# A change to a kernel

A Trainium2 kernel in raw Bass. Each change is traced through the code before it is run; then its result is given, and at the end why.

## The inputs

From the reference program:

~~~python
D_MODEL = 1024
BATCH = 1
SEQ = 256
DEPTH = 1
HEAD_DIM = 64
N_HEADS_FOX = 8
N_HEADS_MOBA = 8
FOX_WIDTH = N_HEADS_FOX * HEAD_DIM
MOBA_WIDTH = N_HEADS_MOBA * HEAD_DIM
MIX_WIDTH = FOX_WIDTH + MOBA_WIDTH
IN_WIDTH = 3 * FOX_WIDTH + 3 * MOBA_WIDTH + N_HEADS_FOX
Q_BLOCK = 128
MOBA_BLOCK = 256
MOBA_TOPK = 3
MOBA_Q_CHUNK = 64
NUM_BUCKETS = 32
MAX_DISTANCE = 128
N_EXPERTS = 32
TOP_K = 4
D_EXPERT = D_MODEL
SWIGLU_LIMIT = 7.0
SWIGLU_ALPHA = 1.702
EXPERT_ROW_BLOCK = 128
RMS_EPS = 1e-6
DEPTH_2 = 2
GRID_W = 64
A_HEADS = 8
A_KV_HEADS = 2
A_GROUPS = A_HEADS // A_KV_HEADS
ROPE_THETA = 10000.0
POOL_WINDOWS = (2, 4, 8, 16)
POOL_GROUP = 128
POOL_WIDTH = POOL_GROUP * len(POOL_WINDOWS)
C_HEADS = 8
NA_ROWS = 8
NA_COLS = 16
A_Q = A_HEADS * HEAD_DIM
A_KV = A_KV_HEADS * HEAD_DIM
C_W = C_HEADS * HEAD_DIM
N_BRANCH = 3
BRANCH_WIDTH = 512
IN_WIDTHS = (A_Q, A_KV, A_KV, POOL_WIDTH, C_W, C_W, C_W, N_BRANCH * D_MODEL)
D_IN = sum(IN_WIDTHS)
D_FF = 2816
CONV_W = 3
def setup_inputs(seed=0):
    out = dict(first_inputs(seed))
    for name, value in second_inputs(seed + 1).items():
        if name != "x":
            out[name + "_2"] = value
    return out
def setup_inputs(seed=0):
    import zlib
    import numpy as np
    out = dict(_drawn_inputs(seed))
    spreads = {}
    factors = {'g_post_ffn': 2.857,
     'b_gate_up': 8.0,
     'b_down': 8.0,
     'qk_norm_q_2': 5.612,
     'qk_norm_k_2': 5.384,
     'conv_b_2': 5.023}
    for name, (base, spread) in spreads.items():
        noise = np.random.default_rng([zlib.crc32(name.encode()), seed]).standard_normal(out[name].shape)
        drawn = base * np.exp(spread * noise) if base else spread * noise
        out[name] = jnp.asarray(drawn.astype(out[name].dtype))
    for name, factor in factors.items():
        out[name] = (out[name] * factor).astype(out[name].dtype)
    return out
~~~

## The kernel

This version passes the check below. Parts that the changes do not touch are left out, as marked.

~~~python
import math
import concourse.bass as bass
import numpy as np
from concourse import mybir
from contextlib import ExitStack
F32 = mybir.dt.float32
F32R = mybir.dt.float32r
I32 = mybir.dt.int32
U32 = mybir.dt.uint32
ALU = mybir.AluOpType
ACT = mybir.ActivationFunctionType
AX_X = mybir.AxisListType.X
P = 128
T = 256
TT = T // P
D = 1024
KC = D // P
UNIT = 2048
HEADS, DH = 8, 64
# ... lines 20 to 26 left out
RING = 6
RING_L = 3
HALVES = 2
MOE_UNITS = 12
STAGED = 6
AHEAD_UNTIL = 28
EXPERTS, TOPK = 32, 4
CAP = 64
# ... lines 35 to 40 left out
GRID_W, GRID_H = 64, T // 64
# ... lines 42 to 46 left out
FT = D_FF // P
# ... lines 48 to 51 left out
COLUMNS = 220
# ... lines 53 to 57 left out
def shape_tables():
    parts = {}
# ... lines 60 to 71 left out
    bands = []
# ... lines 73 to 90 left out
    parts["numbers"] = np.tile(np.arange(T), (P, 1))
    parts["fold"] = np.tile(np.eye(EXPERTS), (P // EXPERTS, 1))
# ... lines 93 to 117 left out
def halves_slots():
# ... lines 119 to 122 left out
    slots, owner, holds = {}, {}, {}
    for l in range(LAYERS):
        for u in SPLIT:
            slot = slot_of(l, u)
# ... lines 127 to 137 stand in the diff
        held_by[u] = of_slot[-1] if of_slot else None
        of_slot.append(u)
        turns[u] = len(of_slot)
    return order, slots, turns, held_by
# ... lines 142 to 144 left out
    def bank(self, name):
        if self.at % 8 == self.held:
            self.at += 1
        b = self.at % 8
        self.at += 1
        self.jobs[name] = [b, self.uses[b], 0]
        self.uses[b] += 1
    def tile(self, name):
        self.bank(name)
        self.tiles += 1
        self.jobs[name][2] = self.tiles
# ... lines 156 to 159 left out
    def attention(self, s, after_scores, after=None):
        for tt in range(TT):
# ... lines 162 to 168 left out
IN1 = [f"{n}{i}" for n in ("qa", "ka", "va", "qb", "kb", "vb") for i in range(2)]
# ... lines 170 to 185 left out
def plan_first():
    p = Plan()
    p.tile("cond")
    def ada_units(r, n):
        if f"ada{r}" not in p.jobs:
            p.bank(f"ada{r}")
        for k in range(n):
            p.unit(f"ada{r}")
# ... lines 194 to 211 stand in the diff
    project(IN1[2:6])
    p.attention("a", lambda: project(IN1[6:]))
    def two_modulations():
        ada_units(1, KC)
        ada_units(2, KC // 2)
        p.held = p.jobs["ada2"][0]
        ada_rows(1)
# ... lines 219 to 233 left out
def plan_layer():
# ... lines 235 to 239 left out
    def project_wide(names):
        for n in names:
            parts = [n + part for part in "ab"]
# ... lines 243 to 293 left out
        self.engine, self.semaphore, self.base, self.n = engine, semaphore, 0, 0
# ... lines 295 to 299 left out
        self.before, self.per_turn = (self.base + self.n if i is not None else 0), per_turn
# ... lines 301 to 304 left out
def build(nc, x_in, c_in, w_ada, b_ada, g_pre_mix, g_post_mix, w_in, b_forget, rel_bias, w_out, g_pre_ffn,
# ... lines 306 to 309 left out
    JF, JL = first.jobs, layer.jobs
    N_UNITS, N_TILES = layer.units, layer.tiles
    with ExitStack() as ctx:
        def sb(name, width, dt=F32, parts=P):
            return ctx.enter_context(nc.sbuf_tensor(name, [parts, width], dt))
        def sem(name):
            return ctx.enter_context(nc.semaphore(name))
# ... lines 317 to 323 left out
        with nc.sbuf_tensor("ring_low", [P, MOE_UNITS * UNIT], F32R) as ring_r:
            pass
        ring = sb("ring", MOE_UNITS * UNIT)
        with nc.sbuf_tensor("hT_hi", [P, KC * T], F32R) as hT_hi_t:
            pass
        hT_t = sb("hT", KC * T)
        hT = hT_t[:, :].rearrange("p (k t) -> p k t", k=KC)
# ... lines 331 to 336 stand in the diff
            pass
        with nc.sbuf_tensor("gated_lo_rest", [P, 12 * T], F32R) as gated_lo_rest_t:
            pass
        mixT_t = sb("mixT", 12 * T)
        mixT = mixT_t[:, :].rearrange("p (c t) -> p c t", c=12)
        with nc.sbuf_tensor("qkv_low", [P, 6 * 1024], F32R) as qkv_r:
            pass
        qkv = sb("qkv", 6 * 1024)
        with nc.sbuf_tensor("consts_low", [P, shape_table.shape[1]], F32R) as consts_r:
            pass
        consts = sb("consts", shape_table.shape[1])
        side = sb("side", 2048)
# ... lines 349 to 352 left out
        def const(name, parts=slice(0, P)):
            a, n = table_at[name]
            return consts[parts, a:a + n]
        def scratch(at, n):
            return ring[:, RING * UNIT + at:RING * UNIT + at + n]
        used = [0]
        def little(n):
            a = used[0]
            used[0] += n
            return small[:, a:a + n]
        def by_tile(a):
            return a.rearrange("p (t e) -> p t e", t=TT)
        ident, ones = const("ident"), const("ones")
        causal, bands = by_tile(const("causal")), const("bands").rearrange("p (s g t) -> p s g t", s=TT, g=4)
        eps, meansq, root, rstd, halves = little(1), little(TT), little(TT), little(TT), little(4)
        top, negtop, total, scale = (little(TT * HEADS) for _ in range(4))
# ... lines 369 to 374 left out
        modrows = [probs_t[:, 2048:2560], qkv[:, 0:512], qkv[:, 512:1024]]
        tables = scratch(4096, 4096).rearrange("p (t h k) -> p t h k", t=TT, h=HEADS)
        turned = scratch(8192, HEADS * (T + P)).rearrange("p (h q) -> p h q", h=HEADS)
        gpre_m, gpost_m, gpre_f, gpost_f = (scratch(1024 * i, 1024) for i in range(4))
        gate_m, gain_f, shift_f, gate_f = gpost_m, gpre_f, gpre_m, mixT_t[:, 2048:3072]
        hT1_hi, mix_lo = (gated_lo_rest_t[:, 0:KC * T].rearrange("p (k t) -> p k t", k=KC) for _ in range(2))
        bands_from, bands_n = table_at["bands"]
        hT1_lo = consts_r[:, bands_from:bands_from + bands_n].rearrange("p (k t) -> p k t", k=KC)
# ... lines 383 to 395 stand in the diff
        with nc.sbuf_tensor("pick_low", [P, KC * EXPERTS], F32R) as pick_r:
            pass
        wrt = sb("wrt", KC * EXPERTS)[:, :].rearrange("p (k e) -> p k e", k=KC)
        brt, logits = little(EXPERTS), by_tile(little(TT * EXPERTS))
        best, bestf, gate4 = (by_tile(little(TT * n)) for n in (8, 8, TOPK))
        gsum = little(TT)
        gates_te, chosen, place = (by_tile(little(TT * EXPERTS)) for _ in range(3))
        nblk, ends, starts = (little(1)[0:EXPERTS, :] for _ in range(3))
        blkpos = by_tile(little(TT * (BLOCKS + 1)))
# ... lines 405 to 443 left out
        slots = numbers[:, 0:CAP]
# ... lines 445 to 464 left out
        def gated_lo(c, n=None):
            part, at_ = (low_1, c) if c < FT - 12 else (low_2, c - (FT - 12))
# ... lines 467 to 478 left out
        columns, next_columns = sb("columns", COLUMNS), sb("next_columns", COLUMNS)
# ... lines 480 to 487 left out
        neighbours = nc.dram_tensor("neighbours", (LAYERS, P, TT, HEADS, T), F32, kind="Internal").ap()
        banks = [ctx.enter_context(nc.psum_tensor(f"bank{b}", [P, 512], F32)) for b in range(8)]
        consts_in, bada_in, gpre_in, small_in, x_in_sem = sem("consts_in"), sem("bada_in"), sem("gpre_in"), sem("small_in"), sem("x_in")
        columns_in, forget_in = sem("columns_in"), sem("forget_in")
# ... lines 492 to 498 stand in the diff
        bands_in, pick_ready = sem("bands_in"), sem("pick_ready")
        landed_l = [sem(f"landed_l{s}") for s in range(RING_L)]
        high_done, low_done, hT_high = (sem(n) for n in ("high_done", "low_done", "hT_high"))
        unit_done, tile_done = sem("unit_done"), sem("tile_done")
        unit_done_l, tile_done_l = sem("unit_done_l"), sem("tile_done_l")
        bank_free = [sem(f"bank_free{b}") for b in range(8)]
        bank_free_l = [sem(f"bank_free_l{b}") for b in range(8)]
        dve_own, act_own, pool_own = sem("dve_own"), sem("act_own"), sem("pool_own")
        negmax_ready, exp_done, prob_ready = (sem(n) for n in ("negmax_ready", "exp_done", "prob_ready"))
        squares, means, roots = sem("squares"), sem("means"), sem("roots")
        h_ready, fox_ready, scan_in, log_in = sem("h_ready"), sem("fox_ready"), sem("scan_in"), sem("log_in")
        table_out, rpb_out, table_in, x_mid = sem("table_out"), sem("rpb_out"), sem("table_in"), sem("x_mid")
        gates_in, gates_exp, route_ready = sem("gates_in"), sem("gates_exp"), sem("route_ready")
        bias_in = sem("bias_in")
        moe_used = [sem(f"moe_used{s}") for s in range(MOE_UNITS)]
        sel_ready, gathered, xrow_ready, xg_turned, xg_ready = (sem(n) for n in ("sel_ready", "gathered", "xrow_ready", "xg_turned", "xg_ready"))
        begins_ready, in_slot_ready, slots_filled, slots_ready, sums_clear = (
            sem(n) for n in ("begins_ready", "in_slot_ready", "slots_filled", "slots_ready", "sums_clear"))
        bias_high, bias_ready, y_high = sem("bias_high"), sem("bias_ready"), sem("y_high")
        clamped, sig_ready, act_ready, act_turned, actT_ready = (sem(n) for n in ("clamped", "sig_ready", "act_ready", "act_turned", "actT_ready"))
        y_ready, moe_done, tile_rows = sem("y_ready"), sem("moe_done"), sem("tile_rows")
        layer_in, params_in, gpost_in = sem("layer_in"), sem("params_in"), sem("gpost_in")
        bias_l_in, bias_masked = sem("bias_l_in"), sem("bias_masked")
        mixed_high, mixed_low, summed, low_copied, gated = (
            sem(n) for n in ("mixed_high", "mixed_low", "summed", "low_copied", "gated"))
        merged_sum, merged_high, hT_chunk = sem("merged_sum"), sem("merged_high"), sem("hT_chunk")
        qk_means, rope_ready, branch_ready, gated_ready = sem("qk_means"), sem("rope_ready"), sem("branch_ready"), sem("gated_ready")
        conv_in, conv_ready, gelu_ready = sem("conv_in"), sem("conv_ready"), sem("gelu_ready")
        out_done, cond_in, bdown_in, neighbours_out = (sem(n) for n in ("out_done", "cond_in", "bdown_in", "neighbours_out"))
# ... lines 528 to 543 left out
        def emptied(name):
            return bank_free[JF[name][0]], JF[name][1] + 1
        def emptied_l(name, l):
            b, use, _ = JL[name]
# ... lines 548 to 554 left out
        def unit_at(slot):
            return ring[:, slot * UNIT:(slot + 1) * UNIT]
# ... lines 557 to 559 left out
            return low_done, l * len(SPLIT) + (SPLIT.index(u) + 1)
        def split_halves(u, l):
            return halves_of[half_slot[l, u]]
        def first_landed(u):
# ... lines 564 to 574 stand in the diff
        def _(sp):
            w_in_v = w_in[0].rearrange("(k p) n -> p k n", p=P)
            w_out_v = w_out[0].rearrange("(k p) n -> p k n", p=P)
            sources = [w_ada[0, P * k:P * k + P, 0:UNIT] for k in range(KC)]
            sources += [w_in_v[:, :, 256 * u:256 * u + 256] for u in range(len(IN1))]
            sources += [w_ada[0, P * k:P * k + P, UNIT:2 * UNIT] for k in range(KC)]
            ada2 = [w_ada[0, P * k:P * k + P, 2 * UNIT:3 * UNIT] for k in range(KC)]
            out_sources = [w_out_v[:, 2 * u:2 * u + 2, :] for u in range(OUT_UNITS)]
            sources += ada2[:KC // 2] + out_sources[:2] + ada2[KC // 2:] + out_sources[2:]
            for u in first_order:
# ... lines 585 to 587 left out
                if first_held[u] is not None:
                    sp.wait_ge(unit_done, first_held[u] + 1)
                elif u == 26:
                    sp.wait_ge(unit_done, KC + len(IN1))
# ... lines 592 to 597 left out
                sp.dma_start(shape, source).then_inc(landed[first_slot[u]], 16)
# ... lines 599 to 602 left out
            def load_unit(e, u):
                if u < KC:
                    sp.dma_start(unit_at(u), hidden_rows(e)[:, u, :]).then_inc(landed_moe[u], 16)
                else:
                    wdn = w_down[0, bass.ds(e, 1)].rearrange("e (v p c) n -> (e p) v (c n)", p=P, c=2)
                    sp.dma_start(unit_at(u), wdn[:, u - KC, :]).then_inc(landed_moe[u], 16)
# ... lines 609 to 617 left out
                    load_staged(e, u)
            sp.wait_ge(*full("bturn7"))
            for u in (0, 1):
                load_staged(1, u)
# ... lines 622 to 637 stand in the diff
            for u in (6, 7):
                load_unit(0, u)
            sp.wait_ge(*full("logits4"))
            load_staged(1, 2)
            sp.wait_ge(*emptied("list"))
# ... lines 643 to 685 left out
        def _(pe):
            seen = Seen()
# ... lines 688 to 695 left out
            def take(name):
                b, use, _ = (JF if state["l"] is None else JL)[name]
                bank_emptied(b, use)
                return banks[b]
            def read(*names):
                jobs, last = JF if state["l"] is None else JL, {}
                for n in names:
                    b, use, _ = jobs[n]
                    last[b] = max(use + 1, last.get(b, 0))
                for b, times in last.items():
                    bank_emptied(b, times)
            def tile(last):
                last.then_inc(tile_done if state["l"] is None else tile_done_l, 1)
            def next_unit():
                u = state["unit"]
                state["unit"] += 1
                if state["l"] is None:
                    pe.wait_ge(*first_landed(u))
# ... lines 714 to 716 left out
            def used(last):
                last.then_inc(unit_done if state["l"] is None else unit_done_l, 1)
            def turn_tile(prefix, tt, shifted=()):
                if shifted:
                    read(*shifted)
                else:
                    pe.wait_ge(h_ready, seen(h_ready))
                for g in range(2):
                    b = take(f"{prefix}{2 * tt + g}")
                    for kk in range(4):
                        c = (4 * g + kk) * P
                        last = pe.transpose(b[:, kk * P:kk * P + P], htok[:, tt, c:c + P], ident)
                    tile(last)
            def next_halves(k):
                state["unit"] += 1
                return unit_halves(k, state["unit"] - 1)
            def unit_halves(k, u):
                if state["l"] is None:
                    pe.wait_ge(low_first, SPLIT_1.index(u) + 1)
                else:
                    pe.wait_ge(*low_half_done(u, state["l"]))
                return [a.rearrange("p (k n) -> p k n", k=k)
# ... lines 739 to 747 stand in the diff
                for i in range(2):
                    for k in range(KC):
                        last = split_product(b[:, i * T:i * T + T], [a[:, k, i * P:i * P + P] for a in w_halves],
                                             [a[:, k, :] for a in hT_halves()], k == 0, k == KC - 1)
                used(last)
            def split_project(name):
                b, w_halves = take(name), next_halves(KC)
# ... lines 755 to 757 left out
            def split_project_tile(b, w_halves, tt, groups=()):
                for k in range(KC):
                    if groups and k % 4 < 3:
                        pe.wait_ge(hT_chunk, seen(hT_chunk))
# ... lines 762 to 766 left out
            def wide_project_T(name):
                w_high, w_low = next_halves(KC)
                for i, part in enumerate("ab"):
                    b = take(name + part)
                    rows = slice(i * P, i * P + P)
                    for k in range(KC):
                        pe.matmul(b[:, :].rearrange("p (h t) -> p h t", h=2), w_high[:, k, rows], hT_both[:, :, k, :],
                                  start=(k == 0), stop=False, skip_group_check=True)
                        last = pe.matmul(b[:, T:2 * T], w_low[:, k, rows], hT_hi[:, k, :], start=False, stop=(k == KC - 1),
                                         skip_group_check=True)
# ... lines 777 to 789 left out
            def split_rows_by_tile(bs, rows, units, await_rows, chunks):
                w_halves = {}
# ... lines 792 to 806 left out
            def split_rows_product(name, rows, chunks, await_rows, by_tile=0):
                bs = [take(f"{name}{j}") for j in range(4)]
                for u in range(chunks // 2):
# ... lines 810 to 813 left out
                    w_halves = next_halves(2)
# ... lines 815 to 839 left out
            def values(s, value):
                for tt in range(TT):
                    pe.wait_ge(prob_ready, seen(prob_ready))
# ... lines 843 to 854 left out
                for p in range(PAIRS):
# ... lines 856 to 858 left out
                    for c in range(TT):
                        for h in pair:
                            o = DH * (h % 2)
                            if causal_only:
                                last = pe.matmul(b[o:o + DH, c * P:T], value(h, c), turned[:, h, c * T:c * T + T - c * P],
                                                 start=(c == 0), stop=(c == TT - 1), skip_group_check=True)
                            else:
                                last = pe.matmul(b[o:o + DH, 0:T], value(h, c), turned_l[:, h, c, :], start=(c == 0),
                                                 stop=(c == TT - 1))
# ... lines 868 to 874 stand in the diff
                    take(f"ada{r}")
                    for j in range(4):
                        pe.matmul(b[32 * j:32 * j + 32, :], pick12[:, 4 * r + j, :], bada, start=True, stop=False)
                for k in ks:
                    weights = first_unit(next_unit())
                    for j in range(4):
                        last = pe.matmul(b[32 * j:32 * j + 32, :], condrep[:, k, :],
                                         weights[:, 512 * j:512 * j + 512], start=False, stop=(k == KC - 1))
                    used(last)
            def ada_rows(r):
                read(f"ada{r}")
# ... lines 886 to 914 stand in the diff
                    last = pe.matmul(b[o:o + DH, 0:T], wfdup[:, k, :], hT[:, k, :], start=(k == 0), stop=(k == KC - 1))
            tile(last)
            project_set(IN1[2:6])
            read(*IN1[0:6])
# ... lines 919 to 1092 left out
            for l in range(LAYERS):
# ... lines 1094 to 1136 left out
                for u in range(6):
                    bs, w_halves = [take(f"branch{u}{i}") for i in range(2)], next_halves(4)
# ... lines 1139 to 1166 left out
        def _(dve):
            own, seen = Chain(dve, dve_own), Seen()
            state = dict(l=None)
            def await_full(name):
                dve.wait_ge(*(full(name) if state["l"] is None else full_l(name, state["l"])))
            def await_own(name):
                dve.wait_ge(*(emptied(name) if state["l"] is None else emptied_l(name, state["l"])))
            def leave(last, name):
                job, free = (JF, bank_free) if state["l"] is None else (JL, bank_free_l)
                last.then_inc(free[job[name][0]], 1)
            def bank(name):
                return banks[(JF if state["l"] is None else JL)[name][0]]
# ... lines 1179 to 1191 left out
            def normalise(between=lambda: None):
                for tt in range(TT):
# ... lines 1194 to 1197 left out
                    dve.tensor_tensor(probs[:, tt, :, 0:n], probs[:, tt, :, 0:n],
                                      scale[:, r].unsqueeze(2).broadcast_to([P, HEADS, n]), ALU.mult).then_inc(prob_ready, 1)
                    if tt == 0:
                        between()
            def row_scale():
                dve.wait_ge(roots, seen(roots))
                own(dve.reciprocal(rstd, root))
# ... lines 1205 to 1207 left out
            def weighted(tt, sources, gate, done):
                for half in range(2):
                    columns_ = slice(512 * half, 512 * half + 512)
                    dve.wait_ge(squares, seen(squares))
                    if half == 1:
                        dve.tensor_tensor(meansq[:, tt:tt + 1], halves[:, 2 * tt:2 * tt + 1],
                                          halves[:, 2 * tt + 1:2 * tt + 2], ALU.add).then_inc(means, 1)
                    done(dve.tensor_tensor(htok[:, tt, columns_], sources[half], gate[:, columns_], ALU.mult), half)
            def tile_rstd(tt):
                dve.wait_ge(roots, seen(roots))
                own(dve.reciprocal(rstd[:, tt:tt + 1], root[:, tt:tt + 1]))
            def layer_rows(prefix, tt, gate):
                if tt == 0:
                    dve.wait_ge(tile_rows, seen(tile_rows))
                else:
                    await_full(f"{prefix}3")
                names = [f"{prefix}{2 * tt + half}" for half in range(2)]
                weighted(tt, [bank(n)[:, :] for n in names], gate, lambda last, half: leave(last, names[half]))
            def layer_scaled(prefix, tt, signal):
                tile_rstd(tt)
                await_own(f"{prefix}{2 * tt + 1}")
                scaled(tt).then_inc(signal, 1)
            dve.memset(eps, EPS)
            dve.memset(zeros, 0.0)
            dve.memset(wfdup, 0.0)
# ... lines 1233 to 1240 stand in the diff
                ada_rows(r, 0, takes)
            def ada_rows(r, first_row, takes):
                for j, what in enumerate(takes, first_row):
                    n, half = f"mod{4 * r + j}", slice(512 * (j % 2), 512 * (j % 2) + 512)
                    await_full(n)
                    leave(what(bank(n)[:, :], half), n)
            def shift(to):
                return lambda row, half: dve.tensor_copy(to[:, half], row)
            def gain(to, g):
                return lambda row, half: dve.scalar_tensor_tensor(out=to[:, half], in0=row, scalar=1.0,
                                                                  in1=g[:, half], op0=ALU.add, op1=ALU.mult)
            def gate(to, g):
# ... lines 1253 to 1300 stand in the diff
                last = dve.tensor_copy(wfdup[:, :, group], wf)
            last.then_inc(forget_in, 1)
            first_low(2, 3)
            await_full("forget")
            leave(dve.tensor_scalar(fz, bank("forget")[0:FOX_ROWS, 0:T], bforget[0:FOX_ROWS, :], None, ALU.add),
                  "forget")
            await_own("forget")
            dve.scalar_tensor_tensor(out=fa, in0=fz, scalar=-1.0, in1=fz, op0=ALU.mult, op1=ALU.max)\
# ... lines 1309 to 1527 left out
            for l in range(LAYERS):
# ... lines 1529 to 1624 left out
                for u in range(BRANCH_UNITS):
                    for i in range(2):
                        n, c = f"branch{u}{i}", 4 * (u % 2) + 2 * i
                        await_full(n)
                        part = gates[u // 2][:, c:c + 2, :]
# ... lines 1630 to 1669 left out
        def _(act):
            own, seen = Chain(act, act_own), Seen()
            state = dict(l=None)
            def await_full(name):
                act.wait_ge(*(full(name) if state["l"] is None else full_l(name, state["l"])))
            def bank(name):
                return banks[(JF if state["l"] is None else JL)[name][0]]
            def leave(last, name):
                job, free = (JF, bank_free) if state["l"] is None else (JL, bank_free_l)
                last.then_inc(free[job[name][0]], 1)
# ... lines 1680 to 1700 left out
            def take_root():
                act.activation(root, meansq, ACT.Sqrt, bias=eps).then_inc(roots, 1)
# ... lines 1703 to 1708 left out
            def tile_root(tt):
                act.activation(root[:, tt:tt + 1], meansq[:, tt:tt + 1], ACT.Sqrt, bias=eps).then_inc(roots, 1)
            def squares_of(tt, sources):
                to = htok[:, tt, :] if state["l"] is None else squared[tt][0]
# ... lines 1713 to 1715 left out
            def layer_squares(prefix, tt):
                if tt == 0:
                    act.wait_ge(tile_rows, seen(tile_rows))
                else:
                    await_full(f"{prefix}3")
                squares_of(tt, [bank(f"{prefix}{2 * tt + half}")[:, :] for half in range(2)])
            def post_root(tt):
                act.wait_ge(means, seen(means))
                tile_root(tt)
            def pre_root(tt, signal):
                act.wait_ge(signal, seen(signal))
                to = qkv[:, 2048 + 1024 * tt:3072 + 1024 * tt] if state["l"] is None else squared[tt][1]
# ... lines 1728 to 1737 stand in the diff
            act.wait_ge(cleared, 1)
            square_x()
            def first_high(*numbers):
                for n in numbers:
                    u = SPLIT_1[n]
                    if HALVES <= n < len(IN1):
                        act.wait_ge(unit_done, SPLIT_1[n - HALVES] + 1)
# ... lines 1745 to 1754 stand in the diff
                    i = int(n[-1])
                    to = views[n[:-1]]
                    if n[0] == "v":
                        copy(n, to[:, :, 256 * i:256 * i + 256])
                    else:
                        copy(n, to[:, 2 * i:2 * i + 2, :], scale=QK_SCALE if n[0] == "q" else 1.0)
            for i in range(2):
                first_high(i + HALVES)
                projections([IN1[i]], proj1)
# ... lines 1764 to 1766 left out
            act.activation(fe, fe, ACT.Ln, bias=ones[0:FOX_ROWS, 0:1]).then_inc(scan_in, 1)
# ... lines 1768 to 1777 left out
            def turn_and_out_high(s, between=()):
# ... lines 1779 to 1781 left out
                for p in range(PAIRS):
                    await_full(f"{s}out{p}")
# ... lines 1784 to 1826 left out
            def rows_high(i):
                act.wait_ge(down_done, i + 1)
                for half in range(2):
                    here = slice(CAP * half, CAP * half + CAP)
                    last = act.activation(y_halves[here, half, :], banks[6][here, :], ACT.Copy,
                                          scale=slot_gate[here, bass.ds(i, 1)])
# ... lines 1833 to 1844 left out
            def turn_high(prefix, tt, column, groups=(0, 1)):
                tokens = slice(P * tt, P * tt + P)
                for g in groups:
                    n = f"{prefix}{2 * tt + g}"
                    await_full(n)
                    for kk in range(4):
                        k = 4 * g + kk
                        last = act.activation(hT_hi[:, k, tokens], bank(n)[:, kk * P:kk * P + P], ACT.Copy,
                                              scale=column[:, k:k + 1])
# ... lines 1854 to 1862 left out
            for l in range(LAYERS):
# ... lines 1864 to 1927 left out
                for i in range(12):
# ... lines 1929 to 1933 left out
                    parts = [gates[f // KC][:, f % KC, :] for f in (2 * i, 2 * i + 1)]
# ... lines 1935 to 1974 left out
                for c in range(UPAIRS):
                    if c >= 2:
                        act.wait_ge(conv_ready, l * (UPAIRS - 1) + (c - 1))
                    for half, name in enumerate(("val", "gate")):
                        n = f"{name}{c}"
                        j = 2 * c + half
                        if j < 3:
                            await_full(n)
                        else:
                            copy_low(n, lambda m: conv[j % 4][:, m, :])
                            take_high(l, FIRST_UP + j + 3)
                            act.wait_ge(summed, seen(summed))
                        for m in range(2):
                            f = FT * half + 2 * c + m
                            last = act.activation(conv[j % 4][:, m, :], up_part(bank, j, m), ACT.Identity, scale=tap(l, 44, f),
                                                  bias=c_bias[:, f:f + 1])
# ... lines 1991 to 2000 left out
        def _(pool):
# ... lines 2002 to 2004 left out
            for layer_ in range(LAYERS):
# ... lines 2006 to 2008 left out
                         ((0, 44), 1, conv_rows[88:132, :]), ((44, 88), 1, along(conv_b, layer_)),
                         ((88, 92), 1, along(pool_scale, layer_))]
                assert len(loads) == COLUMNS_IN
                for rows, i, source in loads:
                    pool.dma_start(params[slice(*rows), layer_, i, :], source).then_inc(columns_in, 16)
            pool.wait_ge(cleared, 1)
            pool.wait_ge(unit_done, KC - 2)
            early = sum(table_at[n][1] for n in ("ident", "ones", "picks"))
            w_f = w_in[0].rearrange("(k p) n -> p k n", p=P)[:, :, 6 * MIX:6 * MIX + HEADS]
            masks, rest = slice(early, bands_from), slice(bands_from + bands_n, shape_table.shape[1])
            loads = [(consts[:, masks], shape_table[:, masks]), (consts[:, rest], shape_table[:, rest]),
                     (wf, w_f), (rel33[0:BUCKETS, :], rel_bias),
                     *[(bforget[group, :], b_forget[0].rearrange("(h a) -> h a", a=1)) for group in fox_groups]]
# ... lines 2022 to 2030 stand in the diff
            pool.wait_ge(table_out, 16)
            pool.dma_start(distances.rearrange("q h d -> q (h d)"),
                           distance_rows.rearrange("h d -> (h d)").partition_broadcast(P)).then_inc(table_out, 16)
# ... lines 2034 to 2043 left out
            for to, source in loads:
                pool.dma_start(to, source).then_inc(vectors_in, 16)
# ... lines 2046 to 2050 left out
            for layer_ in range(LAYERS):
                for r in range(GRID_H):
                    for rk in range(GRID_H):
                        start = layer_ * GRID_W * pitch + (rk - r + NA_ROWS - 1) * RPB_ROW + NA_COLS - 1
                        source = bass.AP(rpb_copies.tensor, start, [[pitch - 1, GRID_W], [RPB_HEAD, HEADS], [1, GRID_W]])
                        to = neighbours[layer_, GRID_W * (r % 2):GRID_W * (r % 2) + GRID_W, r // 2, :,
                                        GRID_W * rk:GRID_W * rk + GRID_W]
                        pool.dma_start(to, source).then_inc(neighbours_out, 16)
            pool.wait_ge(h_ready, 3)
# ... lines 2060 to 2063 left out
            pool.tensor_tensor(bias_halves[1], brows, bias_halves[0].bitcast(F32), ALU.subtract).then_inc(bias_ready, 1)
            def pick_rows(rows):
                pool.tensor_copy(pick_r[:, 0:4 * CAP].rearrange("p (r s) -> p r s", r=4),
                                 ident[:, rows].unsqueeze(2).broadcast_to([P, 4, CAP])).then_inc(pick_ready, 1)
# ... lines 2068 to 2088 left out
            for l in range(LAYERS):
# ... lines 2090 to 2111 left out
                for c in range(UPAIRS):
                    pool.wait_ge(gelu_ready, l * UPAIRS + (c + 1))
                    value, gate = conv[2 * (c % 2)], conv[2 * (c % 2) + 1]
                    high = gated_hi[:, 2 * c:2 * c + 2, :]
# ... lines 2116 to 2137 left out
~~~

## The check

Each version is built for the chip and then run in the instruction-level simulator with its race detector on. The run must end, and the outputs must be finite and agree with the reference within bounds. A version can fail by a data race, a semaphore race, a deadlock, NaN or inf, wrong values, a read of memory that it has not written, or a refusal by the build. The simulator fills memory that was never written with NaN and refuses most reads of bytes that still belong to an earlier tile.

## Change 1, to the kernel above

~~~diff
--- before.py
+++ after.py
@@ -127,11 +127,13 @@
             owner[l, u], slots[l, u], holds[slot] = holds.get(slot), slot, (l, u)
     return slots, owner
 def first_slots():
-    at_bands, at_qkv, at_side, at_htok = range(RING, RING + 4)
+    at_bands, at_qkv, at_side, at_htok, at_tables, at_tables_2, at_probs, at_values = range(RING, RING + 8)
     order = [*range(FIRST_OUT_1 + 2), *OUT_1[2:], *range(FIRST_OUT_1 + 2, LAST_OUT_1)]
-    slots = {u: u % RING for u in range(26)}
-    slots.update({26: at_bands, 27: at_qkv, 28: at_side, 29: at_htok, 30: 2, 31: 3, 32: 4, 33: 5, 38: 0, 39: 1,
-                  34: 2, 35: 3, 36: at_bands, 37: at_side})
+    slots = {u: u for u in range(RING)}
+    slots.update({6: at_tables, 7: at_tables_2, 8: at_probs, 9: at_values})
+    slots.update({u: (u - 10) % RING for u in range(10, 26)})
+    slots.update({26: at_bands, 27: at_qkv, 28: at_side, 29: at_htok, 30: 4, 31: 5, 32: 0, 33: 1, 38: 2, 39: 3,
+                  34: 4, 35: 5, 36: at_bands, 37: at_side})
     turns, held_by, holds = {}, {}, {}
     for u in order:
         of_slot = holds.setdefault(slots[u], [])
@@ -194,18 +196,17 @@
     def ada_rows(r):
         for j in row_order(r):
             p.tile(f"mod{4 * r + j}")
-    def ada(r):
-        ada_units(r, KC)
-        ada_rows(r)
     def project(names):
         for n in names:
             p.bank(n)
             p.unit(n)
-    ada(0)
+    ada_units(0, KC - 2)
     for l in range(LAYERS):
         p.tile(f"columns{l}")
     for j in range(4):
         p.tile(f"h{j}")
+    ada_units(0, 2)
+    p.tile("modcols")
     project(IN1[:2])
     p.tile("table")
     p.tile("forget")
@@ -331,6 +332,8 @@
         x = sb("x", TT * D)[:, :].rearrange("p (t d) -> p t d", t=TT)
         htok_t = sb("htok", TT * D)
         htok = htok_t[:, :].rearrange("p (t d) -> p t d", t=TT)
+        with nc.sbuf_tensor("probs_low", [P, TT * HEADS * T], F32R) as probs_r:
+            pass
         probs_t = sb("probs", TT * HEADS * T)
         probs = probs_t[:, :].rearrange("p (t h k) -> p t h k", t=TT, h=HEADS)
         with nc.sbuf_tensor("out_halves", [P, 1024 + T], F32R) as out_r:
@@ -383,13 +386,14 @@
         mix_hi = hT_hi_t[:, :].rearrange("p (k t) -> p k t", k=KC)
         fox_rhs = side[0:FOX_ROWS, :].rearrange("p (h k) -> p h k", h=HEADS)
         bada, trow = mixT_t[64:76, 2560:3072], mixT_t[96:96 + HEADS, 2048:2560]
-        crow = mixT_t[96:96 + KC, 2560:2560 + P]
+        crow, gprow = (mixT_t[96:96 + KC, 2560 + P * i:2560 + P * i + P] for i in range(2))
         pick12 = const("picks", slice(64, 76))[:, 0:12 * 32].rearrange("p (c m) -> p c m", c=12)
         buckets = const("picks", slice(0, BUCKETS + 1))
         condrep = little(KC * 32).rearrange("p (k m) -> p k m", k=KC)
         wf = little(KC * HEADS).rearrange("p (k n) -> p k n", k=KC)
         wfdup = probs_t[:, 3584:3584 + KC * DH].rearrange("p (k n) -> p k n", k=KC)
         bforget, rel33 = little(1), little(HEADS)
+        gpre_cols, shift_cols, gain_cols = (little(KC) for _ in range(3))
         fcum = little(T)[0:FOX_ROWS, :]
         fz, fa, fe, fm = (probs_t[0:FOX_ROWS, 2560 + T * i:2560 + T * i + T] for i in range(4))
         fox_groups = [slice(a, a + HEADS) for a in range(0, FOX_ROWS, 32)]
@@ -492,7 +496,8 @@
         fox_in, vectors_in = sem("fox_in"), sem("vectors_in")
         cleared, cond_rows = sem("cleared"), sem("cond_rows")
         high_first, low_first, out_high, hT_whole = (sem(n) for n in ("high_first", "low_first", "out_high", "hT_whole"))
-        landed = [sem(f"landed{s}") for s in range(RING + 4)]
+        h1_chunk = sem("h1_chunk")
+        landed = [sem(f"landed{s}") for s in range(RING + 8)]
         first_order, first_slot, first_turn, first_held = first_slots()
         landed_moe = [sem(f"landed_moe{s}") for s in range(MOE_UNITS)]
         landed_staged = [sem(f"landed_staged{s}") for s in range(STAGED)]
@@ -564,11 +569,19 @@
             return landed[first_slot[u]], 16 * first_turn[u]
         def first_unit(u):
             s = first_slot[u]
-            return unit_at(s) if s < RING else (const("bands"), qkv[:, 0:UNIT], side[:, :], htok_t[:, :])[s - RING]
+            if s < RING:
+                return unit_at(s)
+            return (const("bands"), qkv[:, 0:UNIT], side[:, :], htok_t[:, :], unit_at(8), unit_at(9), probs_t[:, 0:UNIT],
+                    qkv[:, 4096:4096 + UNIT])[s - RING]
         def first_halves(u):
             n = SPLIT_1.index(u)
             high = MOE_UNITS - HALVES + n % HALVES if n < len(IN1) else MOE_UNITS - OUT_UNITS + n - len(IN1)
-            return [ring_r[:, slot * UNIT:(slot + 1) * UNIT] for slot in (high, first_slot[u])]
+            s = first_slot[u]
+            if s < RING:
+                low = ring_r[:, s * UNIT:(s + 1) * UNIT]
+            else:
+                low = {RING + 6: probs_r[:, 0:UNIT], RING + 7: qkv_r[:, 4096:4096 + UNIT]}[s]
+            return [ring_r[:, high * UNIT:(high + 1) * UNIT], low]
         def rows_unit(slot):
             return unit_at(slot).rearrange("p (k n) -> p k n", k=2)
         @block.sync
@@ -622,16 +635,16 @@
             sp.wait_ge(*full("bout3"))
             load_staged(1, 4)
             sp.wait_ge(unit_done, 33 + 1)
-            for u in (4, 5):
+            for u in (0, 1):
                 load_unit(0, u)
             sp.wait_ge(unit_done, 35 + 1)
-            for u in (2, 3):
+            for u in (4, 5):
                 load_unit(0, u)
             sp.wait_ge(unit_done, 37 + 1)
             for u in (3, 5):
                 load_staged(1, u)
             sp.wait_ge(unit_done, first.units)
-            for u in (0, 1, 8, 9, 10, 11):
+            for u in (2, 3, 8, 9, 10, 11):
                 load_unit(0, u)
             sp.wait_ge(h_ready, 3)
             sp.wait_ge(*emptied("mod11"))
@@ -739,9 +752,10 @@
                         for a in (first_halves(u) if state["l"] is None else split_halves(u, state["l"]))]
             def hT_halves():
                 return (hT1_hi, hT1_lo) if state["l"] is None else (hT_hi, hT_lo)
-            def split_product(out, a, b, start, stop):
+            def split_product(out, a, b, start, stop, interleaved=False):
                 for i, (a_half, b_half) in enumerate(((0, 0), (1, 0), (0, 1))):
-                    last = pe.matmul(out, a[a_half], b[b_half], start=start and i == 0, stop=stop and i == 2)
+                    last = pe.matmul(out, a[a_half], b[b_half], start=start and i == 0, stop=stop and i == 2,
+                                     skip_group_check=interleaved)
                 return last
             def split_project_T(name):
                 b, w_halves = take(name), next_halves(KC)
@@ -868,7 +882,10 @@
                     tile(last)
             pe.wait_ge(consts_in, 16)
             pe.wait_ge(cond_rows, 1)
-            tile(pe.transpose(take("cond")[:, 0:KC], crow, const("ident", slice(96, 96 + KC))[:, 96:96 + KC]))
+            b, ident8 = take("cond"), const("ident", slice(96, 96 + KC))[:, 96:96 + KC]
+            pe.transpose(b[:, 0:KC], crow, ident8)
+            pe.wait_ge(gpre_in, 16)
+            tile(pe.transpose(b[:, KC:2 * KC], gprow, ident8))
             def ada_units(r, ks):
                 b = banks[JF[f"ada{r}"][0]]
                 if ks[0] == 0:
@@ -886,29 +903,46 @@
                 for j in row_order(r):
                     tile(pe.matmul(take(f"mod{4 * r + j}")[:, :], ones[32 * j:32 * j + 1, :],
                                    modrows[r][32 * j:32 * j + 1, :], start=True, stop=True))
-            def ada(r):
-                ada_units(r, range(KC))
-                ada_rows(r)
             read("cond")
             pe.wait_ge(bada_in, 16)
-            ada(0)
+            ada_units(0, range(KC - 2))
             pe.wait_ge(columns_in, 16 * LAYERS * COLUMNS_IN)
             for l in range(LAYERS):
                 b = take(f"columns{l}")
                 pe.transpose(b[:, 0:P], params[:, l, 0, :], ident)
                 tile(pe.transpose(b[:, P:COLUMNS], params[0:COLUMNS - P, l, 1, :], ident[0:COLUMNS - P, 0:COLUMNS - P]))
-            turn_tile("h", 0)
-            turn_tile("h", 1, ("mod0", "mod1"))
-            read(*[f"h{j}" for j in range(4)])
+            pe.wait_ge(h_ready, seen(h_ready))
+            for g in range(4):
+                b = take(f"h{g}")
+                for kk in range(2):
+                    for tt in range(TT):
+                        c = (2 * g + kk) * P
+                        last = pe.transpose(b[:, kk * T + tt * P:kk * T + tt * P + P], htok[:, tt, c:c + P], ident)
+                tile(last)
+            ada_units(0, range(KC - 2, KC))
+            read("ada0")
+            b = take("modcols")
+            for c in range(4):
+                last = pe.matmul(b[:, 4 * c:4 * c + 4], modrows[0][:, P * c:P * c + P], ident[:, 0:P:32], start=True, stop=True)
+            tile(last)
+            def first_project_T(name):
+                b, w_halves = take(name), next_halves(KC)
+                for k in range(KC):
+                    pe.wait_ge(h1_chunk, k + 1)
+                    for i in range(2):
+                        last = split_product(b[:, i * T:i * T + T], [a[:, k, i * P:i * P + P] for a in w_halves],
+                                             [a[:, k, :] for a in hT_halves()], k == 0, k == KC - 1, True)
+                used(last)
             def project_set(names):
                 for n in names:
                     (split_project if n[0] == "v" else split_project_T)(n)
-            project_set(IN1[0:2])
+            first_project_T(IN1[0])
+            project_set(IN1[1:2])
             pe.wait_ge(small_in, SMALL_IN)
             pe.wait_ge(cleared, 1)
             tile(pe.matmul(take("table")[0:HEADS, :], rel33[0:BUCKETS + 1, :], buckets, start=True, stop=True))
             pe.wait_ge(forget_in, 1)
-            pe.wait_ge(hT_whole, 1)
+            pe.wait_ge(hT_whole, KC)
             b = take("forget")
             for k in range(KC):
                 for o in (0, DH):
@@ -1233,8 +1267,11 @@
             dve.memset(bforget, 0.0)
             dve.memset(rel33[BUCKETS:BUCKETS + 1, :], 1.0).then_inc(cleared, 1)
             await_full("cond")
+            dve.tensor_copy(gpre_cols, bank("cond")[:, KC:2 * KC])
             leave(dve.tensor_copy(condrep, bank("cond")[:, 0:KC].unsqueeze(2).broadcast_to([P, KC, 32])), "cond")
-            dve.wait_ge(gpre_in, 16)
+            for l, to in enumerate((columns, next_columns)):
+                await_full(f"columns{l}")
+                leave(dve.tensor_copy(to[:, :], bank(f"columns{l}")[:, 0:COLUMNS]), f"columns{l}")
             def ada(r, takes):
                 await_full(f"ada{r}")
                 leave(dve.tensor_copy(modrows[r], bank(f"ada{r}")[:, :]), f"ada{r}")
@@ -1253,48 +1290,40 @@
                 return lambda row, half: dve.tensor_tensor(to[:, half], row, g[:, half], ALU.mult)
             row_scale()
             for tt in range(TT):
-                last = dve.scalar_tensor_tensor(out=htok[:, tt, :], in0=x[:, tt, :], scalar=rstd[:, tt:tt + 1], in1=gpre_m,
-                                                op0=ALU.mult, op1=ALU.mult)
-            own(last)
+                last = dve.tensor_scalar(htok[:, tt, :], x[:, tt, :], rstd[:, tt:tt + 1], None, ALU.mult)
+            last.then_inc(h_ready, 1)
             await_full("ada0")
             leave(dve.tensor_copy(modrows[0], bank("ada0")[:, :]), "ada0")
-            for tt in range(TT):
-                parts = [htok[:, tt, 512 * half:512 * half + 512] for half in range(2)]
-                for half, part in enumerate(parts):
-                    await_full(f"mod{2 + half}")
-                    last = dve.scalar_tensor_tensor(out=part, in0=bank(f"mod{2 + half}")[:, :], scalar=1.0, in1=part,
-                                                    op0=ALU.add, op1=ALU.mult)
-                    if tt == 1:
-                        leave(last, f"mod{2 + half}")
-                if tt == 0:
-                    own(last)
-                else:
-                    await_own("mod3")
-                for half, part in enumerate(parts):
-                    await_full(f"mod{half}")
-                    last = dve.tensor_tensor(part, part, bank(f"mod{half}")[:, :], ALU.add)
-                    if tt == 1:
-                        leave(last, f"mod{half}")
-                if tt == 0:
-                    last.then_inc(h_ready, 1)
+            await_full("modcols")
+            by_row = bank("modcols")[:, 0:16].rearrange("p (c j) -> p j c", c=4)
+            dve.tensor_copy(shift_cols.rearrange("p (j c) -> p j c", j=2), by_row[:, 0:2, :])
+            leave(dve.scalar_tensor_tensor(out=gain_cols.rearrange("p (j c) -> p j c", j=2), in0=by_row[:, 2:4, :], scalar=1.0,
+                                           in1=gpre_cols.rearrange("p (j c) -> p j c", j=2), op0=ALU.add, op1=ALU.mult),
+                  "modcols")
+            await_own("modcols")
             def first_low(*numbers):
                 for n in numbers:
                     dve.wait_ge(high_first, n + 1)
                     u = SPLIT_1[n]
                     high, low = first_halves(u)
                     dve.tensor_tensor(low, first_unit(u), high.bitcast(F32), ALU.subtract).then_inc(low_first, 1)
-            for j in range(4):
-                if j == 2:
+            def whole(k):
+                await_full(f"h{k // 2}")
+                last = dve.tensor_scalar(hT[:, k, :], bank(f"h{k // 2}")[:, k % 2 * T:k % 2 * T + T], gain_cols[:, k:k + 1],
+                                         shift_cols[:, k:k + 1], ALU.mult, ALU.add)
+                last.then_inc(hT_whole, 1)
+                if k % 2:
+                    leave(last, f"h{k // 2}")
+            whole(0)
+            for k in range(KC):
+                if k + 1 < KC:
+                    whole(k + 1)
+                dve.wait_ge(hT_whole, k + 1)
+                dve.wait_ge(hT_high, seen(hT_high))
+                dve.tensor_tensor(hT1_lo[:, k, :], hT[:, k, :], hT1_hi[:, k, :].bitcast(F32), ALU.subtract)                    .then_inc(h1_chunk, 1)
+                if k == 0:
                     first_low(0)
-                dve.wait_ge(hT_high, seen(hT_high))
-                part = (slice(0, P), slice(4 * (j % 2), 4 * (j % 2) + 4), slice(P * (j // 2), P * (j // 2) + P))
-                last = dve.tensor_tensor(hT1_lo[part], bank(f"h{j}")[:, :].rearrange("p (k t) -> p k t", k=4),
-                                         hT1_hi[part].bitcast(F32), ALU.subtract)
-                leave(last, f"h{j}")
             first_low(1)
-            for l, to in enumerate((columns, next_columns)):
-                await_full(f"columns{l}")
-                leave(dve.tensor_copy(to[:, :], bank(f"columns{l}")[:, 0:COLUMNS]), f"columns{l}")
             dve.wait_ge(small_in, SMALL_IN)
             dve.wait_ge(cleared, 1)
             for group in fox_groups[:2]:
@@ -1728,10 +1757,10 @@
                 own(act.activation(to, x[:, tt, :], ACT.Square, scale=D ** -0.5, accum_out=meansq[:, tt:tt + 1]))
                 tile_root(tt)
             act.dma_start(crow, c_in[0].rearrange("(k p) -> k p", p=P)).then_inc(cond_in, 16)
+            act.dma_start(gprow, g_pre_mix[0].rearrange("(k p) -> k p", p=P)).then_inc(gpre_in, 16)
             act.dma_start(bada, b_ada[0].rearrange("(r n) -> r n", n=512)).then_inc(bada_in, 16)
             early = sum(table_at[n][1] for n in ("ident", "ones", "picks"))
             act.dma_start(consts[:, 0:early], shape_table[:, 0:early]).then_inc(consts_in, 16)
-            act.dma_start(gpre_m, g_pre_mix[0].partition_broadcast(P)).then_inc(gpre_in, 16)
             act.wait_ge(cond_in, 16)
             act.activation(crow, crow, ACT.Silu).then_inc(cond_rows, 1)
             act.wait_ge(x_in_sem, 16)
@@ -1745,10 +1774,9 @@
                     act.wait_ge(*first_landed(u))
                     act.activation(first_halves(u)[0], first_unit(u), ACT.Copy).then_inc(high_first, 1)
             first_high(0)
-            for j in range(4):
-                await_full(f"h{j}")
-                act.activation(hT1_hi[:, 4 * (j % 2):4 * (j % 2) + 4, P * (j // 2):P * (j // 2) + P],
-                               bank(f"h{j}")[:, :].rearrange("p (k t) -> p k t", k=4), ACT.Copy).then_inc(hT_high, 1)
+            for k in range(KC):
+                act.wait_ge(hT_whole, k + 1)
+                act.activation(hT1_hi[:, k, :], hT[:, k, :], ACT.Copy).then_inc(hT_high, 1)
             first_high(1)
             def projections(names, views):
                 for n in names:
@@ -2022,9 +2050,6 @@
             assert 16 * len(loads) == SMALL_IN
             for to, source in loads:
                 pool.dma_start(to, source).then_inc(small_in, 16)
-            for j in range(4):
-                pool.wait_ge(*emptied(f"h{j}"))
-            pool.tensor_tensor(hT, hT1_hi.bitcast(F32), hT1_lo.bitcast(F32), ALU.add).then_inc(hT_whole, 1)
             pool.dma_start(side[0:FOX_ROWS, :], fox_table).then_inc(fox_in, 16)
             pool.wait_ge(*emptied("table"))
             pool.dma_start(distance_rows, trow).then_inc(table_out, 16)
~~~

### Trace

1. The diff, in order.
- `first_slots`: 14 slots; unit 6 to slot 10, 7 to 11, 8 to 12, 9 to 13; units 10 to 25 use `(u - 10) % RING`; units 30 to 35, 38 and 39 rotate.
- `plan_first`: `ada0` split 6 + 2 around `columns` and `h`; the `mod0..3` tiles go, `modcols` comes.
- `probs_r`: an F32R alias of `probs`.
- `gprow` in `mixT_t[96:104, 2688:2816]`; three `little(KC)`.
- `h1_chunk`, four more `landed`; `first_unit` and `first_halves` extended.
- `sp`: MoE slots reordered. `split_product` gains `interleaved`.
- PE: a second transpose in `cond`, `h` by chunk, `modcols`, `first_project_T`, `hT_whole` at KC.
- DVE: `gpre_cols`, columns earlier, `whole`, chunked `hT1_lo`.
- ACT: `gprow` load, `hT1_hi` per chunk. Pool: its `hT` sum removed.

2. Slots. Unit 6 is `unit_at(8)`, ring columns 16384 to 18431, the first half of `tables`; unit 7 is the second half. Unit 8 takes `probs_t[:, 0:2048]`. Its neighbours are `modrows[0]` at 2048:2560, `fz..fm` at 2560:3584 and `wfdup` at 3584:4096, so nothing overlaps. Unit 9 takes `qkv[:, 4096:6144]`; `pre_root` uses only 2048 to 4095. If 4096 up is the area of later projections, they write it after the qa1 product in PE order. Where `square_x` drops its squares is left out.

3. Reuse of ring slots. Unit 10 takes slot 0 and is held by unit 0; unit 15 takes slot 5; unit 16 slot 0 after 10; unit 25 slot 3. Then 30 to 4, 31 to 5, 32 to 0, 33 to 1, 38 to 2, 39 to 3, 34 to 4, 35 to 5. At `unit_done` 34, slots 0 and 1 have had their last unit, and `for u in (0, 1)` loads them. At 36, slots 4 and 5 are finished. Slots 2 and 3 wait for `first.units`. The new order agrees with the map.

4. PSUM banks. The plan gives cond 0, ada0 1, columns 2 and 3, h0 to h3 4 to 7, modcols 0, qa0 1, qa1 2. Is bank 1 reused while `ada0` is open? No: qa0's `take` follows `read("ada0")`. PE issues in the plan's order, so tile and unit numbering agree. `ada_units(0, range(KC - 2, KC))` has `ks[0] == 6`, takes no bank, and stops at k = 7.

5. The conditioning operands. `gprow` is [8,128] on partitions 96 to 103 with a matching `ident8`; its load is closed by `pe.wait_ge(gpre_in, 16)`. DVE copies `cond[:, 8:16]` to `gpre_cols` before the later `own` in `row_scale`, so that write has completed before its use. The size of `small`, which gains 24 columns, is left out.

6. `modcols`. For c, `modrows[0][:, P * c:P * c + P]` against `ident[:, 0:P:32]` gives out[p, 4c + j] = modrows[32j, 128c + p]. All 128 partitions of `modrows[0]` are written from the four 32-row products. `by_row` reorders to k = 4j + c, with j 0,1 the shift and 2,3 the scale, as the old `mod0..3` had it. `await_own("modcols")` waits on the later of the two DVE writes, so both columns are ready.

7. `h` tiles. For g = 0, chunks 0 and 1 with two token tiles fill columns 0:512; g = 3 holds chunks 6 and 7. `whole(k)` reads `h{k // 2}` at `k % 2 * T`: k = 0 gives columns 0:256 of h0, k = 5 columns 256:512 of h2, k = 7 those of h3. This matches. On odd k one instruction carries both `hT_whole` and a bank increment; the printed code shows no limit on that, and the Trainium skill does not say.

8. Does the DVE/ACT chunk chain stall? DVE issues `whole(0)`, `whole(1)`, waits `hT_whole` 1 and `hT_high` 1. ACT has done `first_high(0)`, which needs only unit 8 landed, then chunk 0. DVE writes `hT1_lo[0]`, then `first_low(0)` finds `high_first` 1. At k = 7 it waits `hT_whole` 8, already incremented. PE waits `h1_chunk` k + 1. No cycle appears. `hT` shares bytes with `hT_hi`, but `hT1_hi` lies in `mixT` columns 0 to 2047 and `hT1_lo` in the bands, which `pool` skips. Other waits on `hT_high`, which rises 8 instead of 4 here, are left out apart from the relative `seen` one.

9. The `hT_whole` wait at `KC` before `forget` covers the DVE writes which replace the Pool sum. The removed Pool waits on `emptied("h{j}")` served only that sum.

10. `first_project_T`, by hand. `b` is bank 1, 512 fp32 per partition, exactly 2 KiB. The loop is k outside, i inside, with `start` given as `k == 0` and `interleaved` True. Trip k = 0, i = 0: the first matmul has start, clears the bank, writes columns 0:256 and sets their bits; two more add. Trip k = 0, i = 1: `start and i == 0` inside `split_product` is again true, so a matmul with start goes to columns 256:512. Does that touch columns 0:256? By the Trainium skill's PSUM page, the first-matmul flag clears the written bits over the whole 2 KiB bank on each quadrant written, here all four, whatever columns are named. The bits of columns 0:256 are now clear while their data stays.

11. Trip k = 1, i = 0: start is False and the bits are clear, so `a[0] * b[0]` overwrites the k = 0 partial sum; the other two products add. Middle trip k = 4 adds normally, no start occurring again. Last trip k = 7 stops. Thus columns 0:256 hold the sum over k = 1 to 7 only, while columns 256:512 hold all eight. The same page states that two groups open at once in one bank and quadrant cannot both use that flag, and that no error is raised.

12. Is there a closing line? `split_project_T` runs i outside and k inside, so its first group has ended before the second start. `wide_project_T` gives start to a single matmul spanning both halves. Neither form is used here; `skip_group_check=interleaved` turns off the group check for these matmuls. The lost part is one eighth of the contraction for 128 rows of `qa0`, two of the eight fox heads' queries, for every token. Those queries feed scores, attention, the router's top 4 and all that follows, so the error is finite and not small.

13. Weighing. The slot map, the `modcols` layout and the chunk handshakes close on printed lines. The left-out places (`square_x`, `small`, other `hT_high` waits) and the doubled increment are only possible faults. The cleared bits in `first_project_T` occur on every schedule, with nothing racing and nothing unwritten. The forecast is a run which ends with finite outputs that differ from the reference.

Verdict before the run: it gives wrong values (chance of passing: 5 in 100).

### Result

The version was refused by the build.

~~~text
AssertionError: I-7692: 2 semaphore updates (hT_whole, bank_free4) on one instruction; bass accepts 1. The compiler would reject bank_free4. Put bank_free4 on a later instruction.
  line 1200, in build: @block.vector
  line 1320, in _: whole(k + 1)
  line 1316, in whole: leave(last, f"h{k // 2}")
  line 1210, in leave: last.then_inc(free[job[name][0]], 1)
~~~

## Trying a fix

The message says that one instruction updates hT_whole and bank_free4. The call is whole(k + 1) at k = 0, so whole(1) reads h0 in bank 4, and the change put hT_whole and then leave on the same tensor_scalar. Step 7 saw this pair and let it pass; k = 3, 5 and 7 repeat it for banks 5 to 7. Every later DVE compute instruction of the loop already has its one update, so the release is given a carrier. A memset of a gpre_cols column serves: those columns are dead once await_own("modcols") has passed, and the wait on hT_whole puts the release after the bank's last read. Steps 10 and 11 also hold: in first_project_T the start at k = 0, i = 1 clears the bits of columns 0:256, so only i = 0 may start.

~~~diff
--- before.py
+++ after.py
@@ -932,5 +932,5 @@
                     for i in range(2):
                         last = split_product(b[:, i * T:i * T + T], [a[:, k, i * P:i * P + P] for a in w_halves],
-                                             [a[:, k, :] for a in hT_halves()], k == 0, k == KC - 1, True)
+                                             [a[:, k, :] for a in hT_halves()], k == 0 and i == 0, k == KC - 1, True)
                 used(last)
             def project_set(names):
@@ -1313,6 +1313,4 @@
                                          shift_cols[:, k:k + 1], ALU.mult, ALU.add)
                 last.then_inc(hT_whole, 1)
-                if k % 2:
-                    leave(last, f"h{k // 2}")
             whole(0)
             for k in range(KC):
@@ -1320,4 +1318,6 @@
                     whole(k + 1)
                 dve.wait_ge(hT_whole, k + 1)
+                if k % 2:
+                    leave(dve.memset(gpre_cols[:, k:k + 1], 0.0), f"h{k // 2}")
                 dve.wait_ge(hT_high, seen(hT_high))
                 dve.tensor_tensor(hT1_lo[:, k, :], hT[:, k, :], hT1_hi[:, k, :].bitcast(F32), ALU.subtract)                    .then_inc(h1_chunk, 1)
~~~

Each instruction now carries one update, and each h bank is still released once, after both its chunks were read. PE needs none of these releases before h1_chunk is complete, so no cycle arises. With one start per bank, the first write to columns 256:512 finds clear bits and overwrites, and both halves sum eight chunks. The risks are places never yet simulated: the new slots in probs and qkv, and left-out waits. Chance of passing: 62 in 100.

The patched version passed the check.

The run confirms that the build accepts the patched version and that its outputs agree in the simulator; it was not run on a chip. The patch cures the fault for the check and keeps the chunked start of `qa0`. It adds four small memsets, and each `h` bank is released later in DVE's order. For odd k the release now comes after the waits and the `hT1_lo` subtraction of chunk k - 1, after `first_low(0)` where k is 1, after `whole(k + 1)` where there is one, and after the wait on `hT_whole`. The memsets were not run without the changed start in `first_project_T`, so that hunk is not proven alone.

## Why change 1 failed

The rule comes from the message: Bass accepts one semaphore update on an instruction such as this `tensor_scalar`. The kernel before the change kept the two apart: the Pool sum carried `hT_whole`, and DVE's `hT1_lo` subtraction carried only `leave`.

The second fault, which no run showed alone, rests on the Trainium skill's PSUM page: two accumulation groups open at once in one bank and quadrant cannot both use the first-matmul flag.

On a chip. The build refuses this version, so no program exists and nothing reaches a chip.

The trace in hindsight. Step 7 reached the very lines: "on odd k one instruction carries both `hT_whole` and a bank increment". It then left the matter open, and step 13 ranked it as merely possible, behind a fault that needs a built program. The removed DVE code pointed the other way: `if tt == 1:` `leave(last, ...)` and `if tt == 0:` `last.then_inc(h_ready, 1)` never meet on one instruction, and no other printed instruction shows two increments.

Step 13's forecast of a run that ends "with finite outputs" is therefore false, since the build stops first. Steps 10 to 12 describe a second fault, which no run of the failing version could reach. Their reading of the PSUM page holds, and the patched version does not have the fault, because it passes `k == 0 and i == 0`.

To carry over. When a change in raw Bass adds a semaphore update to an instruction, directly or through a helper such as `leave`, count the updates on that one instruction along every branch that the code can take; a second `then_inc` is refused at build time, before any fault in the values can show.
